# A change to a kernel

A Trainium2 kernel in raw Bass. Each change is traced through the code before it is run; then its result is given, and at the end why.

## The inputs

From the reference program:

~~~python
D_MODEL = 1024
BATCH = 1
SEQ = 1024
DEPTH = 1
N_Q_HEADS = 8
N_KV_HEADS = 2
HEAD_DIM = 64
WINDOW = 128
ATTN_BLOCK = WINDOW
ROPE_THETA = 10000.0
MLSTM_HEADS = 4
MLSTM_HEAD_DIM = 128
MLSTM_CHUNK = 64
CONV_WIDTH = 4
D_FF = -(-8 * D_MODEL // (3 * 256)) * 256
NORM_EPS = 1e-6
ATTN_Q_WIDTH = N_Q_HEADS * HEAD_DIM
ATTN_KV_WIDTH = N_KV_HEADS * HEAD_DIM
MLSTM_WIDTH = MLSTM_HEADS * MLSTM_HEAD_DIM
IN_SPLIT_SIZES = (ATTN_Q_WIDTH, ATTN_KV_WIDTH, ATTN_KV_WIDTH,
                  MLSTM_WIDTH, MLSTM_WIDTH, MLSTM_WIDTH, MLSTM_WIDTH,
                  MLSTM_HEADS, MLSTM_HEADS, D_MODEL, D_MODEL)
IN_WIDTH = sum(IN_SPLIT_SIZES)
RET_HEADS = 8
DSA_HEADS = 8
RET_WIDTH = RET_HEADS * HEAD_DIM
DSA_WIDTH = DSA_HEADS * HEAD_DIM
MIX_WIDTH = RET_WIDTH + DSA_WIDTH
IDX_HEADS = 8
IDX_DIM = 64
TOPK_MAX = 256
RET_CHUNK = 128
Q_BLOCK = 128
D_FF_2 = 2816
CONV_WIDTH_2 = 3
EPS = 1e-6
_drawn_inputs = setup_inputs
def setup_inputs(seed=0):
    out = dict(first_inputs(seed))
    for name, value in second_inputs(seed + 1).items():
        if name != "x":
            out[name + "_2"] = value
    return out
def setup_inputs(seed=0):
    import zlib
    import numpy as np
    out = dict(_drawn_inputs(seed))
    spreads = {}
    factors = {'conv_b': 8.0,
     'attn_sinks': 7.722,
     'mix_norm_post_2': 4.027,
     'ffn_norm_pre_2': 3.753,
     'ffn_norm_post_2': 5.511,
     'conv_b_2': 7.57}
    for name, (base, spread) in spreads.items():
        noise = np.random.default_rng([zlib.crc32(name.encode()), seed]).standard_normal(out[name].shape)
        drawn = base * np.exp(spread * noise) if base else spread * noise
        out[name] = __import__('jax').numpy.asarray(drawn.astype(out[name].dtype))
    for name, factor in factors.items():
        out[name] = (out[name] * factor).astype(out[name].dtype)
    return out
~~~

## The kernel

This version passes the check below. Parts that the changes do not touch are left out, as marked.

~~~python
import itertools
import numpy as np
from contextlib import ExitStack
import concourse.bass as bass
from concourse import mybir
F32 = mybir.dt.float32
R32 = mybir.dt.float32r
I32 = mybir.dt.int32
ALU = mybir.AluOpType
ACT = mybir.ActivationFunctionType
AX = mybir.AxisListType
P = 128
SEQ = 1024
D = 1024
TB = SEQ // P
# ... lines 16 to 20 left out
QH, KVH, HD = 8, 2, 64
# ... lines 22 to 32 left out
class Chain:
# ... lines 34 to 40 left out
    def note(self, ins):
        ins.then_inc(self.sem, 1)
        self.k += 1
# ... lines 44 to 46 left out
        at = self.base + self.k
# ... lines 48 to 64 left out
        at = self.cursor
# ... lines 66 to 71 left out
    core.cursor = min(core.cursor, at)
# ... lines 73 to 90 left out
    one = cst["ones"][:, 0:1]
    one = one if len(x.shape) == 2 else one.unsqueeze(2)
    return nc.gpsimd.tensor_tensor(out, x, one.to_broadcast(list(x.shape)), ALU.mult)
def in_chunks(eng, round_, chain=None, per=0):
# ... lines 95 to 101 left out
class Opening:
# ... lines 103 to 105 left out
        self.core, self.nc, self.loads, self.rest = core, core.nc, loads, rest
# ... lines 107 to 142 left out
        nc, ps = self.nc, self.core.ps
# ... lines 144 to 169 left out
    def vector(self, dve, split):
        nc, modc, ps, col = self.nc, self.modc, self.core.ps, self.col
        chain = Chain(dve, self.own)
# ... lines 173 to 175 left out
        for n in range(2 * KD):
# ... lines 177 to 185 left out
            else:
                ins = nc.vector.scalar_tensor_tensor(self.acc[:, j, :], self.wt[:, k, :], col("c")[:, k:k + 1], self.acc[:, j, :], ALU.mult, ALU.add)
# ... lines 188 to 239 left out
    def gpsimd(self, pool):
        nc, ms, rs = self.nc, self.ms, self.rs
        pool.wait_ge(self.const_got, 16 * len(self.loads))
        for half in range(2):
            at = slice(4 * half, 4 * half + 4)
# ... lines 245 to 256 left out
        self.core, self.wt, self.acc, self.modc, self.cst, self.col = core, wt, acc, modc, cst, col
# ... lines 258 to 294 left out
class Angles:
# ... lines 296 to 302 left out
    def reduce(self, dve, chain):
# ... lines 304 to 307 left out
        for part in self.zeros:
            chain.note(nc.vector.memset(part, 0.0))
        chain(nc.vector.tensor_copy(self.posf[:, :], self.pos[:, :]))
        for t in range(TB):
            chain.note(nc.vector.tensor_scalar(self.ang[:, t, :], self.cst["inv_freq"], self.posf[:, t:t + 1], None, ALU.mult))
# ... lines 313 to 324 left out
    def sines(self, act):
        act.wait_ge(self.reduced, 1)
        for half in range(2):
            part = slice(half * HD // 2, (half + 1) * HD // 2)
# ... lines 329 to 331 left out
def rows_phase(core, stage, h, wv, chunks, cos, sin, cst, late, ahead):
    nc = core.nc
    with ExitStack() as scope:
# ... lines 335 to 345 left out
        width = [sum(b - a for a, b in ch["cols"]) for ch in chunks]
# ... lines 347 to 362 left out
        with nc.Block() as block:
            @block.sync
            def _(sp):
                def weights(c):
                    for k in range(KD):
# ... lines 368 to 370 left out
                        for a, b in chunks[c]["cols"]:
# ... lines 372 to 435 left out
            def _(dve):
# ... lines 437 to 443 left out
                for n, (c, t) in enumerate(items):
# ... lines 445 to 453 left out
                    for q, (at, heads, *_) in enumerate(ropes):
                        cs = slice(at, at + heads * HD)
# ... lines 456 to 469 left out
                    for q, (at, heads, outs) in enumerate(ropes):
                        for head, to in outs(heads):
                            cs = slice(at + head * HD, at + head * HD + (heads * HD if len(outs(heads)) == 1 else HD))
                            o = slice(to, to + cs.stop - cs.start)
# ... lines 474 to 483 left out
            def _(act):
                def split(c):
                    for k in range(KD):
                        act.wait_ge(raw_got[k], 16 * sum(len(ch["cols"]) for ch in chunks[:c + 1]))
# ... lines 488 to 523 left out
        self.core, self.nc, self.raw, self.w, self.src, self.h = core, core.nc, raw, w, src, h
# ... lines 525 to 539 left out
        self.core, self.nc, self.cst, self.if_rows, self.b_i, self.b_f = core, core.nc, cst, if_rows, b_i, b_f
# ... lines 541 to 596 left out
        for q, at in enumerate(LANES):
# ... lines 598 to 613 left out
def window_phase(core, at, h, wv, qT, kT, v, sink, yaT, taps, conv_bias, qkT, soT, gates_of, cst):
    nc, lay = core.nc, core.lay
    n_qk, n_o = 2 * MH, MH
    M, U = n_qk + n_o, 2 * TB
# ... lines 618 to 632 left out
    ps = lambda j: core.ps[:, 2 * j:2 * j + 2, :].rearrange("p b n -> p (b n)")
    column = lambda m: OFF_MQK + m * P if m < n_qk else OFF_MO + (m - n_qk) * P if m < M else OFF_GA
    with nc.Block() as block:
# ... lines 636 to 651 left out
        def _(pe):
# ... lines 653 to 666 left out
            def scores(u):
# ... lines 668 to 670 left out
                for q in range(4):
                    pair, base = (4 * g + q) // 2, HD * (q % 2)
                    rows = slice(base, base + HD)
# ... lines 674 to 833 left out
def recurrent_phase(core, at, h, wv, wba, wbm, qT, kT, v, R, gcol, dec, yaT, soT, w_norm, ya, ym, mT, spill, next_w, cst):
    nc, lay = core.nc, core.lay
    E, KB = MD + 1, MH
    STEPS, EVERY, M = 2 * KD * KD, 12, 2 * KD
# ... lines 838 to 861 left out
    with nc.Block() as block:
# ... lines 863 to 900 left out
        def _(pool):
# ... lines 902 to 918 left out
            for st in range(STEPS):
# ... lines 920 to 932 left out
        def _(pe):
# ... lines 934 to 991 left out
            def branches(i):
                m, hf = i // 2, i % 2
                tok = slice(hf * HALF, (hf + 1) * HALF)
# ... lines 995 to 1005 left out
            for st in range(STEPS):
# ... lines 1007 to 1020 left out
        def _(dve):
# ... lines 1022 to 1037 left out
            def carry(n):
                dve.wait_ge(inter_done, n + 1)
                dve.wait_ge(state_done, n + 1)
                for hd in range(MH):
                    moved = nc.vector.scalar_tensor_tensor(state[:, hd, :], state[:, hd, :], dec[:, n + hd * TB:n + hd * TB + 1],
                                                           head_at(UPDATE, hd), ALU.mult, ALU.add)
                    (chain if hd == MH - 1 else chain.note)(moved)
                dve.sem_inc(state_ready, 1)
            def numerators(n):
                dve.wait_ge(intra_done, n + 1)
                dve.wait_ge(inter_out, n * MH + MH)
                for a, b in enumerate(INTRA):
                    two = core.ps[:, b, 0:2 * E].rearrange("p (h e) -> p h e", e=E)
                    (chain if a else chain.note)(nc.vector.tensor_tensor(num[:, 2 * a:2 * a + 2, :], two, num[:, 2 * a:2 * a + 2, :], ALU.add))
# ... lines 1052 to 1074 left out
            def gated(n):
                dve.wait_ge(h_turned, n + 1)
                for hd in range(MH):
# ... lines 1078 to 1080 left out
                    (chain if hd == MH - 1 else chain.note)(moved)
                dve.sem_inc(y_out, 1)
            def ya_low(k):
                tok = slice(0, SEQ)
                dve.wait_ge(ya_hi, k + 1)
                nc.vector.tensor_tensor(ya(k, tok).lo, yaT[:, k, :], ya(k, tok).hi.bitcast(F32), ALU.subtract).then_inc(ya_lo, 1)
            def ym_low(k):
                tok = slice(0, SEQ)
# ... lines 1089 to 1113 left out
            for i in range(M):
# ... lines 1115 to 1118 left out
                chain.note(nc.vector.tensor_tensor(g[:, :], g[:, :], core.ps[:, banks + 1, :], ALU.mult))
# ... lines 1120 to 1123 left out
        def _(act):
# ... lines 1125 to 1154 left out
            for st in range(STEPS):
# ... lines 1156 to 1168 left out
                if st == EVERY * TB:
                    act.wait_ge(h_ready, TB)
                    for k in range(KB):
                        nc.scalar.activation(ya(k, slice(0, SEQ)).hi, yaT[:, k, :], ACT.Copy).then_inc(ya_hi, 1)
                if st == EVERY * (TB + 1) + 2:
                    act.wait_ge(y_out, TB)
                    for k in range(KB):
                        nc.scalar.activation(ym(k, slice(0, SEQ)).hi, soT[:, k, :], ACT.Copy).then_inc(ym_hi, 1)
            for s in range(M - 1, 2 * M):
                sigmoid(s)
class Up:
    CONV, UNITS = 2, 2
    def __init__(self, core, at, h, wg, wu, spill, late, next_w, conv=None):
        self.core, self.nc, self.h, self.sources, self.spill, self.late, self.conv = core, core.nc, h, (wg, wu), spill, late, conv
# ... lines 1183 to 1253 left out
    def sp(self, sp):
# ... lines 1255 to 1261 left out
        def load(i, s):
            cols = bass.ds(i * (2 * P) + 2 * self.CONV * P, 2 * P)
            sp.dma_start(self.pairs_raw[:, s], self.sources[s][:, :, cols]).then_inc(self.pair_got[s], 16)
        for j in range(2):
            spill(slice(j, j + 1), j + 1, j)
# ... lines 1267 to 1269 left out
        for j in range(2):
            spill(slice(2 + j, 3 + j), 2 + j + 1, j)
# ... lines 1272 to 1295 left out
        at = i * 14 + (7 * s + p + 1)
# ... lines 1297 to 1344 left out
        nc, core, h = self.nc, self.core, self.h
        def first(n, hf, turned=()):
# ... lines 1347 to 1426 left out
    def act(self, act, following):
        nc, y = self.nc, self.y
        def base(i, j, s):
            taps, bias = self.conv
            at = lambda row: slice(i * 2 + (row * 2 * FT + s * FT + j), i * 2 + (row * 2 * FT + s * FT + j) + 1)
# ... lines 1432 to 1457 left out
        for j, (first, end) in enumerate(self.shares()):
# ... lines 1459 to 1551 left out
        chain = Chain(dve, self.own)
# ... lines 1553 to 1565 left out
        def old(i, j, before=lambda: None):
# ... lines 1567 to 1583 left out
        for j, (first, end) in enumerate(self.shares()):
# ... lines 1585 to 1660 left out
class Closing:
    BANKS = [0, 1, 2, 3, 4, 5, 6, 7, 0, 1, 2, 3, 6, 7, 1, 3]
    def __init__(self, core, at, tile, kt, wv, gain, mix, x_dram, out_dram, cst, h=None, h_gain=None, h_shift=None, late_banks=(5, 7, 1, 3), first=(), acts=None, before=None):
        self.core, self.nc, self.tile, self.kt, self.wv, self.gain, self.mix = core, core.nc, tile, kt, wv, gain, mix
# ... lines 1665 to 1669 left out
        self.late_banks, self.first, self.acts, self.before = late_banks, first, acts, before
# ... lines 1671 to 1719 left out
    def parts(self, u):
        k, slot = self.at_step(u)
        wide = slice(slot, slot + (2 if u < self.kt else 1))
# ... lines 1723 to 1800 left out
        first, many = (0, 8) if u < self.kt else (8 + (u - self.kt) // self.kt * 4, 4)
# ... lines 1802 to 1861 left out
    def take(self, dve, i):
        t, c = self.place(i)
        self.product(dve, i)
        part = slice(c * HALF, (c + 1) * HALF)
# ... lines 1866 to 1880 left out
    def value(self, n):
        return self.val[n // KD][n % KD % len(self.val[n // KD])][:, :]
    def low(self, dve, n):
# ... lines 1884 to 1886 left out
        self.nc.vector.tensor_tensor(part.lo, self.value(n), part.hi.bitcast(F32), ALU.subtract).then_inc(self.lo_made, 1)
# ... lines 1888 to 1951 left out
    def shape(self, act, n):
# ... lines 1953 to 1956 left out
        self.nc.scalar.activation(self.value(n), self.core.ps[:, self.turn_bank(n), :], ACT.Identity, scale=self.h_gain[:, k:k + 1],
# ... lines 1958 to 1994 left out
    def norm_roots(self, pool, chain, half):
        nc, at = self.nc, slice(4 * half, 4 * half + 4)
# ... lines 1997 to 1999 left out
    def high(self, pool, n):
        pool.wait_ge(self.val_ready, n + 1)
        self.nc.gpsimd.tensor_scalar(self.h.half(n % KD, n // KD).hi, self.value(n), 1.0, 0.0, ALU.mult, ALU.add).then_inc(self.hi_made, 1)
    def pool(self, pool, ahead=None):
        kt = self.kt
        chain = Chain(pool, self.summed)
# ... lines 2006 to 2009 left out
        for v in range(-2, 2 * kt):
            if v + 2 < 2 * kt:
                self.split_w(pool, kt + v + 2)
            if v == 1:
                self.row_roots(pool, chain, slice(0, 4), 7)
# ... lines 2015 to 2019 left out
        self.row_roots(pool, chain, slice(4, 6), 13)
        self.row_roots(pool, chain, slice(6, 8), 15)
# ... lines 2022 to 2081 left out
def scores_phase(core, stage, closing, h, wv, base, tables, tables_dram, cos, sin, cst, k_hi, k_lo, av, iw, bias, first_raw, first_w):
# ... lines 2083 to 2085 left out
    early = COS = 2 * TB * HD
# ... lines 2087 to 2114 left out
    with nc.Block() as block:
# ... lines 2116 to 2256 left out
        def _(dve):
# ... lines 2258 to 2263 left out
            def rope(n):
# ... lines 2265 to 2283 left out
                chain.note(nc.vector.tensor_tensor(a, src, co, ALU.mult))
                chain.note(nc.vector.tensor_tensor(b[:, :, 0:HD // 2], src[:, :, HD // 2:HD], lo, ALU.mult))
# ... lines 2286 to 2289 left out
            def keys_low(t):
                at = turn_bank(place[S_, t, 0])
                dve.wait_ge(turn_hi, t + 1)
                for j in range(2):
                    ins = nc.vector.tensor_tensor(k_lo[j][:, t * P:(t + 1) * P], core.ps[:, at, j * P:(j + 1) * P],
# ... lines 2295 to 2297 left out
            def add_up(n):
# ... lines 2299 to 2302 left out
                if q:
                    ins = nc.vector.scalar_tensor_tensor(part, src, iw[:, t, q:q + 1], part, ALU.mult, ALU.add)
# ... lines 2305 to 2379 left out
                if n >= 4:
                    act.wait_ge(added, n - 3)
                src = core.ps[:, 4 + 2 * (n % 2):6 + 2 * (n % 2), :].rearrange("p b n -> p (b n)")[:, 0:SPAN[t]]
                nc.scalar.activation(rel[n % 4][:, 0:SPAN[t]], src, ACT.Relu).then_inc(relu_done, 1)
            stage.scalar(act)
            closing.act(act, ahead)
            for t in range(4, TB):
                closing.new_square(act, t)
            act.wait_ge(small_got, 32)
            for k in range(KD):
                nc.scalar.activation(ws.hi[:, k, :], ws_raw[:, k, :], ACT.Copy).then_inc(ws_hi, 1)
            for t in range(4, TB):
                closing.scale_row_late(act, t)
            parts_high(2)
            copies(0)
            copies(1)
            keys_high(0)
            closing.shape(act, KD)
            closing.shape(act, KD + 1)
            copies(2)
            keys_high(1)
            for n in range(KD + 2, KD + 6):
                closing.shape(act, n)
            copies(3)
            closing.shape(act, KD + 6)
            keys_high(2)
            closing.shape(act, KD + 7)
            parts_out(2, 0)
            parts_out(2, 1)
            parts_high(3)
            keys_high(3)
            copies(4)
            copies(5)
            parts_out(3, 0)
            keys_high(4)
            copies(6)
            parts_out(3, 1)
            keys_high(5)
            copies(7)
            keys_high(6)
            keys_high(7)
            for n in range(len(units)):
                relu(n)
                if n < 4 * RH and n % RH == 2:
                    parts_high(4 + n // RH)
                if n < 4 * RH and n % RH in (4, 7):
                    parts_out(4 + n // RH, n % RH // 6)
        @block.gpsimd
        def _(pool):
            def parts_low(t):
                pool.wait_ge(q_hi, t - 1)
                nc.gpsimd.tensor_tensor(q_rows[:, :, 1, :], rr[:, t % 2, :].rearrange("p (h e) -> p h e", e=HD),
                                        q_rows[:, :, 0, :].bitcast(F32), ALU.subtract).then_inc(q_lo, 1)
            stage.gpsimd(pool)
            closing.pool(pool)
            closing.last_roots()
            for k in range(KD):
                pool.wait_ge(ws_hi, k + 1)
                nc.gpsimd.tensor_tensor(ws.lo[:, k, :], ws_raw[:, k, :], ws.hi[:, k, :].bitcast(F32), ALU.subtract).then_inc(ws_lo, 1)
            parts_low(2)
            for n in range(KD, 2 * KD):
                closing.high(pool, n)
            for t in range(3, TB):
                parts_low(t)
            pool.wait_ge(first_got, 16)
            split_tile(nc, pool, passed, first_hi, 1, first_raw[:, :, :], first_w[:, :, :], first_done)
            pool.wait_ge(first_done, 1)
SPAN = [(t + 1) * P for t in range(TB)]
AT = [sum(SPAN[:t]) for t in range(TB)]
PICKED = range(TOPK // P, TB)
NP_ = len(PICKED)
SUMMED = (NP_ - 3, NP_ - 2, NP_ - 1, NP_ - 4)
LONG, SHORT = range(NP_ - 3, NP_), range(NP_ - 3)
BITS = 31
TOP_STEPS = 15
mask_of = lambda masks, j: masks[:, AT[PICKED[j]] - AT[PICKED[0]]:AT[PICKED[j]] - AT[PICKED[0]] + SPAN[PICKED[j]]]
class TopK:
    def __init__(self, core, scope, bias, tops):
        self.core, self.nc, self.bias, self.tops = core, core.nc, bias, tops
        self.cand, self.later, self.fell = (core.sb(scope, n, [P, NP_], I32) for n in ("cand", "later", "fell"))
# ... lines 2460 to 2465 stand in the diff
        self.gt = core.sb(scope, "gt", [P, SEQ], mybir.dt.bfloat16)
        self.masked, self.counted, self.above, self.summed, self.marked, self.signed, self.cut = (core.sem(n) for n in (
            "masked", "counted", "above", "summed", "marked", "signed", "cut"))
    def rows(self, j):
        return self.bias[:, AT[PICKED[j]]:AT[PICKED[j]] + SPAN[PICKED[j]]]
    def span(self, a, j):
        return a[:, 0:SPAN[PICKED[j]]]
    def value(self, a):
        return a[:, :].bitcast(F32)
    def begin(self, dve, chain):
        nc, sign, cnt, need = self.nc, self.sign, self.cnt, self.need
        chain(nc.vector.memset(self.cand[:, :], 1 << (BITS - 1)))
        for j in range(NP_):
            chain(nc.vector.tensor_scalar(self.span(self.gt, j), self.rows(j), 0.0, 0.0, ALU.is_ge, ALU.add, accum_out=cnt[:, j:j + 1]))
        chain(nc.vector.tensor_scalar(sign[:, :], cnt[:, :], TOPK - 0.5, None, ALU.is_ge))
        for j in range(NP_):
            other = float(SPAN[PICKED[j]] - TOPK + 0.5)
            chain(nc.vector.tensor_scalar(need[:, j:j + 1], sign[:, j:j + 1], TOPK - 0.5 - other, other, ALU.mult, ALU.add))
        chain(nc.vector.tensor_copy(self.bar, need[:, :]))
        chain(nc.vector.tensor_scalar(sign[:, :], sign[:, :], 2.0, -1.0, ALU.mult, ALU.add))
        for j in range(NP_):
            nc.vector.tensor_scalar(self.rows(j), self.rows(j), sign[:, j:j + 1], None, ALU.mult).then_inc(self.signed, 1)
    def cut_rows(self, act):
        for j in range(NP_):
            act.wait_ge(self.signed, j + 1)
            high = self.rows(j).bitcast(mybir.dt.bfloat16).rearrange("p (n two) -> p n two", two=2)[:, :, 1:2]
            self.nc.scalar.activation(mask_of(self.tops, j).unsqueeze(2), high, ACT.Copy).then_inc(self.cut, 1)
# ... lines 2493 to 2499 stand in the diff
            if j in group:
                nc.vector.tensor_scalar(mask_of(self.masks, j), self.compared(j, n), at[:, j:j + 1], None, ALU.is_ge).then_inc(self.masked, 1)
        for j in group:
# ... lines 2503 to 2510 stand in the diff
            if n or m:
                act.wait_ge(self.counted, n * len(SUMMED) + m)
            self.nc.scalar.activation(mask_of(self.masks, j), mask_of(self.masks, j), ACT.Copy,
                                      accum_out=self.cnt[:, j:j + 1]).then_inc(self.counted, 1)
    def decide(self, dve, chain, n, group):
# ... lines 2516 to 2525 stand in the diff
        if j == 0:
            chain(nc.vector.tensor_tensor(need[:, :], self.value(self.cand), self.sign[:, :], ALU.mult))
        else:
            dve.wait_ge(self.marked, j)
        nc.vector.tensor_scalar(self.span(self.gt, j), self.rows(j), self.sign[:, j:j + 1], need[:, j:j + 1], ALU.mult, ALU.is_le).then_inc(self.above, 1)
        chain(nc.vector.tensor_scalar(self.span(self.eq, j), self.rows(j), self.sign[:, j:j + 1], need[:, j:j + 1], ALU.mult, ALU.is_equal))
    def sum_above(self, act, j):
        act.wait_ge(self.above, j + 1)
        self.nc.scalar.activation(self.span(self.gt, j), self.span(self.gt, j), ACT.Copy, scale=-FAR, accum_out=self.cnt[:, j:j + 1]).then_inc(self.summed, 1)
    def add_up(self, dve, chain, j):
        e = self.span(self.eq, j)
        chain(self.nc.vector.tensor_tensor_scan(self.span(self.cum, j), e, e, 0.0, ALU.add, ALU.max))
    def choose(self, dve, chain, j):
        nc, e, c, cnt = self.nc, self.span(self.eq, j), self.span(self.cum, j), self.cnt[:, j:j + 1]
        dve.wait_ge(self.summed, j + 1)
        chain(nc.vector.tensor_scalar(cnt, cnt, -1.0 / FAR, float(TOPK - SPAN[PICKED[j]]), ALU.mult, ALU.add))
        chain(nc.vector.scalar_tensor_tensor(e, c, cnt, e, ALU.is_le, ALU.mult))
    def mark(self, dve, j):
        self.nc.vector.scalar_tensor_tensor(self.rows(j), self.span(self.eq, j), FAR, self.span(self.gt, j), ALU.mult, ALU.add).then_inc(self.marked, 1)
class Retention:
    def __init__(self, core, scope, mixT, qT, v_d, k_d, kr, vr, gr, sw, cst):
        self.core, self.nc, self.cst, self.mixT, self.qT = core, core.nc, cst, mixT, qT
        self.v_d, self.k_d, self.kr, self.vr, self.gr, self.sw = v_d, k_d, kr, vr, gr, sw
        self.kc, self.qx = core.sb(scope, "k_turned", [P, 4, P]), core.sb(scope, "q_decayed", [P, 4, P])
        self.sq, self.state = core.sb(scope, "square", [P, RH, HD]), core.sb(scope, "state", [P, 4, 2, HD])
        self.ms = core.sb(scope, "mean_sq", [P, 2, RH])
        self.kr_got, self.vr_got = ([core.sem(f"{n}{j}") for j in range(2)] for n in ("kr_got", "vr_got"))
        (self.kz_done, self.qx_done, self.s_done, self.s_out, self.st_ready, self.o_done, self.o_read,
         self.sq_done, self.sum_ready, self.root, self.rows_ready) = (core.sem(n) for n in (
            "kz_done", "qx_done", "s_done", "s_out", "st_ready", "o_done", "o_read", "sq_done", "sum_ready",
            "root", "rows_ready"))
        self.aged = core.sem("aged")
        self.heads = lambda a: a.rearrange("p (h e) -> p h e", e=HD)
    def pairs(self, h):
        return slice(HD * (h % 2), HD * (h % 2) + HD)
    def load(self, sp, r, spilled):
        if r >= 2:
            sp.wait_ge(self.o_done, r - 1)
        sp.wait_ge(spilled[r % 2], 16 * (r // 2 + 1))
        sp.dma_start(self.kr[:, r % 2, :], self.k_d[0, r * P:(r + 1) * P, :]).then_inc(self.kr_got[r % 2], 16)
        sp.wait_ge(spilled[r % 2], 16 * ((TB + r) // 2 + 1))
        sp.dma_start(self.vr[:, r % 2, :], self.v_d[0, r * P:(r + 1) * P, :]).then_inc(self.vr_got[r % 2], 16)
    def turn_keys(self, pe, r):
        pe.wait_ge(self.kr_got[r % 2], 16 * (r // 2 + 1))
        for j in range(4):
            last = self.nc.tensor.transpose(self.core.ps[:, 3, j * P:(j + 1) * P], self.kr[:, r % 2, j * P:(j + 1) * P], self.cst["ident"])
        return last
    def scores(self, pe, r, turn_out, keys_at):
        pe.wait_ge(turn_out, keys_at + 1)
        if r:
            pe.wait_ge(self.s_out, r)
        for h in range(RH):
            last = self.nc.tensor.matmul(self.core.ps[:, 4 + h % 2, h // 2 * P:(h // 2 + 1) * P], self.kc[self.pairs(h), h // 2, :],
                                         self.qT[self.pairs(h), r // 4, h // 2, r % 4 * P:(r % 4 + 1) * P], start=True, stop=True)
        last.then_inc(self.s_done, 1)
    def outputs(self, pe, r):
        nc, ps, vr = self.nc, self.core.ps, self.heads(self.vr[:, r % 2, :])
        pe.wait_ge(self.kz_done, r + 1)
        pe.wait_ge(self.vr_got[r % 2], 16 * (r // 2 + 1))
        pe.wait_ge(self.st_ready, r + 1)
        if r:
            pe.wait_ge(self.o_read, r)
        for h in range(RH):
            nc.tensor.matmul(ps[self.pairs(h), 7, h // 2 * HD:(h // 2 + 1) * HD], self.heads(self.kr[:, r % 2, :])[:, h, :], vr[:, h, :],
                             start=True, stop=True)
        pe.wait_ge(self.s_out, r + 1)
        pe.wait_ge(self.qx_done, r + 1)
        for j in range(4):
            nc.tensor.matmul(ps[:, 6, j * P:(j + 1) * P], self.qx[:, j, :], self.state[:, j, :, :], start=True, stop=False)
            for a in range(2):
                last = nc.tensor.matmul(ps[:, 6, j * P + a * HD:j * P + (a + 1) * HD], self.sw[:, a, j, :], vr[:, 2 * j + a, :],
                                        start=False, stop=bool(a))
        last.then_inc(self.o_done, 1)
    def turn_outputs(self, pe, r):
        pe.wait_ge(self.rows_ready, r + 1)
        for j in range(4):
            last = self.nc.tensor.transpose(self.core.ps[:, 3, j * P:(j + 1) * P], self.gr[r % 3][:, j * P:(j + 1) * P], self.cst["ident"])
        return last
    def decays(self, pool, r, turned, keys_at):
        nc = self.nc
# ... lines 2606 to 2640 left out
    def gated(self, dve, chain, r, act_read, silu_at):
# ... lines 2642 to 2649 left out
        for a in range(2):
            own, to = self.state[self.pairs(a), :, a, :], self.core.ps[self.pairs(a), 7, 0:4 * HD].rearrange("p (j e) -> p j e", e=HD)
            (chain if a else chain.note)(nc.vector.tensor_tensor(own, own, to, ALU.add))
# ... lines 2653 to 2658 left out
Q_, K_, V_, G_, A_ = range(5)
STEPS_IN = [0, 0] + [1] * 6 + [0] + [1] * 7 + [1, 2, 1, 1, 2, 1, 1, 1] + [1] * TB + [0] * (TB + 1)
STEPS = [sum(STEPS_IN[:n]) for n in range(len(STEPS_IN) + 1)]
assert STEPS[-1] == BITS
# ... lines 2663 to 2665 left out
        self.core, self.nc, self.q_tiles, self.k_parts, self.av, self.bias, self.attT, self.cst = core, core.nc, q_tiles, k_parts, av, bias, attT, cst
# ... lines 2667 to 2692 left out
        for at in range(0, SPAN[t], HALF):
# ... lines 2694 to 2815 left out
def spread_phase(core, h, wv, cos, sin, cst, bias, retention_of, spill, q_rows, q_tiles, tops, sparse_of, first_w, next_w, next_raw, next_first):
# ... lines 2817 to 2821 left out
    with ExitStack() as scope:
        top = TopK(core, scope, bias, tops)
# ... lines 2824 to 2827 left out
        att = sparse_of(top.marked)
# ... lines 2829 to 2837 left out
        for t in range(TB):
            turns += [(K_, t)] + ([(G_, t - 3)] if t >= 3 else [])
        turns += [(G_, TB - 3), (G_, TB - 2), (G_, TB - 1)]
        place = {what: n for n, what in enumerate(turns)}
        roped, rows_no = [0], [0]
        for c, t in items:
            roped.append(roped[-1] + (c in (Q_, K_, A_)))
            rows_no.append(rows_no[-1] + (c != G_))
# ... lines 2846 to 2864 left out
        with nc.Block() as block:
            @block.sync
            def _(sp):
# ... lines 2868 to 2874 left out
                for n in range(N + 1):
# ... lines 2876 to 2887 left out
                    if (c, t) == (V_, 5) or c == G_ and 0 < t < TB - 1:
                        if c == V_:
                            sp.wait_ge(top.masked, TOP_STEPS * len(SUMMED) + 1)
# ... lines 2891 to 2897 left out
            def _(pe):
# ... lines 2899 to 2954 left out
                def bank_free(n):
                    last = n - 3 if items[n][0] != A_ else n - 2
                    if n >= 3:
                        if items[last][0] in (V_, G_):
# ... lines 2959 to 2965 left out
                for n, (c, t) in enumerate(items):
                    if c == Q_ or t > 1 or (c, t) == (A_, 0):
                        bank_free(n)
                    elif t == 0:
                        bank_free(n)
                        if c == G_:
                            bank_free(n + 1)
                    if c == G_ and t == 0:
# ... lines 2974 to 2981 left out
                    elif c == G_ and t == 1:
                        ret.outputs(pe, 0)
                        ret.scores(pe, 1, turn_out, place[K_, 1])
                    elif c == G_:
# ... lines 2986 to 2988 left out
                        if t >= 3:
                            turn_free((G_, t - 3))
# ... lines 2991 to 2994 left out
                        ret.scores(pe, t, turn_out, place[K_, t])
                        steps(n, 5, KD)
                    elif c == A_:
                        if t == 0:
                            steps(n, 0, 2)
                            bank_free(n + 1)
                            steps(n + 1, 0, 2)
                            pair(n, 2, 3)
                        if t < 3:
                            turn_free((G_, TB - 3 + t))
                            ret.turn_outputs(pe, TB - 3 + t).then_inc(turned, 1)
                        if t == 0:
                            ret.outputs(pe, TB - 1)
                            pair(n, 3, KD)
                        if t >= 2:
                            attending(n, t)
                    elif c == Q_ and t == 0:
                        steps(0, 0, 2)
                        steps(1, 0, 2)
                        pair(0, 2, KD - 2)
                        steps(0, KD - 2, KD)
                        steps(1, KD - 2, KD)
                    elif t > 1:
                        steps(n, 0, KD)
                    elif t == 0:
                        steps(n, 0, 3)
                        bank_free(n + 1)
                        steps(n + 1, 0, 3)
                        pair(n, 3, 5)
                        if c == K_:
                            turn_free(items[n - 2])
                            turn_rows(n - 2).then_inc(turned, 1)
                        pair(n, 5, KD)
                        if c == K_:
                            turn_free(items[n - 1])
                            turn_rows(n - 1).then_inc(turned, 1)
                    if c == Q_ and t > 1:
                        turn_free(items[n - 2])
                        turn_rows(n - 2).then_inc(turned, 1)
                for u in range(LATE, TB * RH):
                    unit(u)
                    if u in (16, 20):
                        turn_parts(TB - 2 + (u == 20))
                    if u == 23:
                        pe.wait_ge(dve_read, roped[N])
                    if u in SUMS_AFTER:
                        att.turn_sums(pe, SUMS_AFTER[u])
                for half in range(2):
                    att.values(pe, TB * RH - 2, half)
                att.turn_sums(pe, TB - 1)
            @block.vector
            def _(dve):
                chain = Chain(dve, own)
                ret.begin(dve, chain)
                top.begin(dve, chain)
                def rope(n):
                    c, t = items[n]
                    product(dve, n)
                    src = core.ps[:, bank(n), :].rearrange("p (h e) -> p h e", e=HD)
                    row_slot_free(dve, n)
                    if roped[n]:
                        dve.wait_ge(rr_ready, roped[n])
                    a, b = (x.rearrange("p (h e) -> p h e", e=HD) for x in (rr[:, rows_no[n] % 2, :], turned_by[:, :]))
                    co = cos[:, t:t + 1, :].to_broadcast([P, RH, HD])
                    lo = sin[:, t:t + 1, 0:HD // 2].to_broadcast([P, RH, HD // 2])
                    hi = sin[:, t:t + 1, HD // 2:HD].to_broadcast([P, RH, HD // 2])
                    chain.note(nc.vector.tensor_tensor(a, src, co, ALU.mult))
                    chain.note(nc.vector.tensor_tensor(b[:, :, 0:HD // 2], src[:, :, HD // 2:HD], lo, ALU.mult))
                    chain(nc.vector.tensor_tensor(b[:, :, HD // 2:HD], src[:, :, 0:HD // 2], hi, ALU.mult))
                    dve.sem_inc(dve_read, 1)
                    if c == A_:
                        nc.vector.tensor_tensor(a, a, b, ALU.add).then_inc(rr_ready, 1)
                def beside(n):
                    if n and items[n - 1][0] in (Q_, K_, A_):
                        rope(n - 1)
                    elif n and items[n - 1][0] == G_:
                        ret.gated(dve, chain, items[n - 1][1], act_read, TB + items[n - 1][1] + 1)
                for n in range(N + 1):
                    for at, s in enumerate(range(STEPS[n], STEPS[n + 1])):
                        top.compare(dve, chain, s, LONG)
# ... lines 3075 to 3080 stand in the diff
                        if s == BITS - 1:
                            top.decide(dve, chain, s, SHORT)
                    if n == A_ * TB + 4:
                        att.maximum(dve, chain, 0)
                        att.maximum(dve, chain, 1)
                    if STEPS[n] == STEPS[n + 1]:
                        beside(n)
                    if n < N and items[n][0] == G_:
                        ret.decay(dve, items[n][1])
                    r = n - 1 - G_ * TB
                    if 0 <= r < TB:
                        ret.scaled(dve, r)
                    j = n - A_ * TB - 1
                    first, second = EARLY[j + 1] if j + 1 in EARLY else ((), ())
                    beside_scan, beside_marks, at_end = (first, second[0:1], second[1:]) if first else (second[0:1], second[1:], ())
                    for u in beside_scan[0:1]:
                        att.rows_of(dve, chain, u)
                    if j in range(NP_):
                        top.add_up(dve, chain, j)
                    for u in beside_scan[1:]:
                        att.rows_of(dve, chain, u)
                    if j in range(NP_):
                        top.choose(dve, chain, j)
                        top.mark(dve, j)
                    for u in beside_marks:
                        att.rows_of(dve, chain, u)
                    if j == -1:
                        dve.wait_ge(turned, place[G_, TB - 3] + 1)
                    if j + 1 in range(NP_):
                        top.above_at(dve, chain, j + 1)
                    for u in at_end:
                        att.rows_of(dve, chain, u)
                for u in range(LATE, TB * RH):
                    att.rows_of(dve, chain, u)
                    if SUMS_AFTER.get(u, 3) < 3:
                        att.scaled(dve, SUMS_AFTER[u])
                att.taken(dve, TB - 1)
            @block.gpsimd
            def _(pool):
                def add_turned(n):
                    pool.wait_ge(dve_read, roped[n + 1])
                    a = rr[:, rows_no[n] % 2, :]
                    nc.gpsimd.tensor_tensor(a, a, turned_by[:, :], ALU.add).then_inc(rr_ready, 1)
                def lows(c, first=0, last=KD):
                    for k in range(first, last):
                        n = c * KD + k
                        pool.wait_ge(hi_done, n + 1)
                        nc.gpsimd.tensor_tensor(w.lo[:, k, :], raw[:, n % 4, :], w.hi[:, k, :].bitcast(F32), ALU.subtract).then_inc(lo_done, 1)
                pool.sem_inc(hi_done, 2)
                pool.sem_inc(lo_done, 2)
                lows(Q_, 2)
                for c in (Q_, K_):
                    for t in range(TB - 2):
                        add_turned(c * TB + t)
                    lows(c + 1, 0, 4)
                    add_turned(c * TB + TB - 2)
                    lows(c + 1, 4, KD)
                    add_turned(c * TB + TB - 1)
                lows(G_)
                for r in range(TB):
                    ret.decays(pool, r, turned, place[K_, r])
                    if r:
                        ret.age(pool, r - 1)
                        ret.roots(pool, r - 1)
                lows(A_)
                ret.age(pool, TB - 1)
                ret.roots(pool, TB - 1)
                for t in range(TB):
                    n = A_ * TB + t + 1
                    pool.wait_ge(q_hi, t + 1)
                    nc.gpsimd.tensor_tensor(q_rows[:, :, 1, :], rr[:, (rows_no[n - 1]) % 2, :].rearrange("p (h e) -> p h e", e=HD),
                                            q_rows[:, :, 0, :].bitcast(F32), ALU.subtract).then_inc(q_lo, 1)
                pool.wait_ge(top.marked, NP_)
                pool.wait_ge(next_got, 16)
                split_tile(nc, pool, passed, next_hi, 1, next_raw, next_first, next_done)
                for t in range(TB):
                    att.widen(pool, t)
                pool.wait_ge(next_done, 1)
            @block.scalar
            def _(act):
# ... lines 3161 to 3184 left out
                def gates(n):
                    t = items[n][1]
                    product(act, n)
                    if t >= 3:
                        act.wait_ge(turned, place[G_, t - 3] + 1)
                    nc.scalar.activation(ret.gr[t % 3][:, :], core.ps[:, n % 3, :], ACT.Silu).then_inc(act_read, 1)
                highs(0, 2, KD)
                top.cut_rows(act)
                for n in range(N):
                    c, t = items[n]
                    if c == G_:
# ... lines 3196 to 3198 left out
                        if t >= 3:
                            turn_done((G_, t - 3))
# ... lines 3201 to 3203 left out
                    elif c == A_ and t < 3:
                        turn_done((G_, TB - 3 + t))
# ... lines 3206 to 3210 left out
                    if (c, t) == (G_, TB - 1):
                        gates(n)
                    for s in range(STEPS[n], STEPS[n + 1]):
                        top.count(act, s)
# ... lines 3215 to 3223 left out
                    if c == G_ and t < TB - 1:
# ... lines 3225 to 3242 left out
                    if first and j in range(NP_):
                        top.sum_above(act, j)
                    for u in second[1:]:
                        att.probs_of(act, u)
                    if not first and j in range(NP_):
                        top.sum_above(act, j)
# ... lines 3249 to 3263 left out
    out, at = {}, 0
# ... lines 3265 to 3268 left out
def block_kernel(nc, dram, out, const_names, ret_names):
    tile_of = lambda w: w.rearrange("a (k p) n -> p (a k) n", p=P)
    wide_of = lambda names: sum(w for _, w in names)
    blk = lambda t: slice(t * P, (t + 1) * P)
    whole = lambda heads: [(0, 0)]
    H, FREE, X = 7.5, 7.5 + 64, 7.5 + 160
    with ExitStack() as ctx:
        core = Core(nc, dram)
        core.ps = ctx.enter_context(nc.psum_tensor("psum", [P, 8, 512], F32))
# ... lines 3278 to 3282 left out
        cols = core.sb(ctx, "cols", [P, wide_of(small_layouts())])
        ones = core.sb(ctx, "ones", [P, P])
        pos, bif, sink = core.sb(ctx, "pos", [P, TB], I32), core.sb(ctx, "bif", [MH, 2]), core.sb(ctx, "sink", [P, 2, 4])
# ... lines 3286 to 3290 left out
        by_name = views(cols, small_layouts())
# ... lines 3292 to 3298 left out
        early, last = 136, wide_of(const_names) - HD // 2
        opening = Opening(core, dict(x=(FREE + 98, FREE + 120), xT=(FREE + 36.5, FREE + 16), wt=H + 32, acc=FREE),
                          [(pos[:, :], dram["pos"]), (cols[:, :], dram["cols"]), (consts[:, 0:early], dram["consts"][:, 0:early]),
                           (consts[:, last:], dram["consts"][:, last:])],
                          [(consts[:, early:last], dram["consts"][:, early:last]), (bif[:, :], dram["bif"]), (sink[:, :, :], dram["sink"])],
# ... lines 3304 to 3307 left out
        rows_phase(core, opening, h, w_in, [
            dict(cols=[(OFF_KV, OFF_MQK), (OFF_IF, OFF_GA)],
# ... lines 3310 to 3313 left out
            dict(cols=[(OFF_QA, OFF_KV)], ropes=[(0, QH, whole)], turned=4, out=lambda t: qT[:, :, blk(t)]),
            dict(cols=[(OFF_MV, OFF_MO)], copies=[(0, 4 * MD, lambda t: v_rows[:, t, :, 0:MD], ACT.Copy, 1.0)]),
# ... lines 3316 to 3322 left out
        window_phase(core, dict(raw=FREE + 98, w=w_tiles, y=FREE + 106, sc=FREE + 114, pr=FREE + 122, pT=FREE + 130, mask=FREE + 32.5), h, w_in,
                     qT, kT, v, sink, yaT, col("conv_w"), col("conv_b"), qkT, soT,
                     lambda: Gates(core, [FREE + a for a in (122, 126, 130, 32.5, 62, 61.25)], if_rows, bif[:, 0:1], bif[:, 1:2], cst,
                                   lane, R, gcol, dec, v_rows[:, :, :, MD:MD + 1]), cst)
# ... lines 3327 to 3329 left out
        recurrent_phase(core, dict(raw=FREE + 98, w=w_tiles, wb_raw=FREE + 32.5, wb=FREE + 52.5, sg=(FREE + 62, FREE + 134.25), work=FREE + 122, sq=FREE + 52.5),
                        h, w_in, tile_of(dram["w_branch_attn"]), tile_of(dram["w_branch_mlstm"]), qkT[:, 0:4, :], qkT[:, 4:8, :], v_rows, R, gcol, dec,
                        yaT, soT, col("mlstm_norm_w"), lambda k, tok: Pair(yaT_hi[k][:, tok], yaT_lo[:, k, tok]),
                        lambda k, tok: Pair(ymT_hi[:, k, tok], ymT_lo[:, k, tok]), mT,
                        nc.dram_tensor("gates_kept", [2 * KD, P, HALF], F32, kind="Internal").ap(), tile_of(dram["w_out"])[:, 0, :], cst)
# ... lines 3335 to 3420 left out
def kernel(**inputs):
# ... lines 3422 to 3430 left out
    arrays["cols"] = _np.concatenate([given[n].reshape(-1, 128).T for n, _ in small_layouts()], axis=1)
# ... lines 3432 to 3441 left out
~~~

## The check

Each version is built for the chip and then run in the instruction-level simulator with its race detector on. The run must end, and the outputs must be finite and agree with the reference within bounds. A version can fail by a data race, a semaphore race, a deadlock, NaN or inf, wrong values, a read of memory that it has not written, or a refusal by the build. The simulator fills memory that was never written with NaN and refuses most reads of bytes that still belong to an earlier tile.

## Change 1, to the kernel above

~~~diff
--- before.py
+++ after.py
@@ -2460,6 +2460,7 @@
         self.sign, self.cnt, self.need = (core.sb(scope, n, [P, NP_]) for n in ("sign", "cnt", "need"))
         self.bar = core.ps[:, 7, 4 * HD:4 * HD + NP_]
         self.below = core.ps[:, 7, 5 * HD:5 * HD + NP_].bitcast(I32)
+        self.after = core.ps[:, 7, 6 * HD:6 * HD + NP_].bitcast(I32)
         at = core.cursor
         self.masks = core.sb(scope, "masks", [P, sum(SPAN[t] for t in PICKED)], mybir.dt.bfloat16)
         self.eq, self.cum = (core.lay(at / 1024 + 4 * n, name, [P, SEQ]) for n, name in enumerate(("eq", "cum")))
@@ -2493,7 +2494,7 @@
     def compared(self, j, n):
         return mask_of(self.tops, j) if n < TOP_STEPS else self.rows(j)
     def compare(self, dve, chain, n, group):
-        nc, at, cols = self.nc, self.value(self.cand), slice(group.start, group.stop)
+        nc, at = self.nc, self.value(self.cand)
         if n == 0 and group is LONG:
             dve.wait_ge(self.cut, NP_)
         for j in SUMMED:
@@ -2503,8 +2504,13 @@
             if j not in SUMMED:
                 chain.note(nc.vector.tensor_scalar(mask_of(self.masks, j), self.compared(j, n), at[:, j:j + 1], 0.0, ALU.is_ge, ALU.add,
                                                    accum_out=self.cnt[:, j:j + 1]))
+    def early(self, n):
+        return n < STEPS[G_ * TB] - 2
+    def trial(self, n):
+        return self.cand if n == BITS - 1 else self.after if self.early(n) else self.later
+    def next_trials(self, dve, chain, n):
         if n < BITS - 1:
-            chain.note(nc.vector.tensor_scalar(self.later[:, cols], self.cand[:, cols], 1 << (BITS - 2 - n), None, ALU.bitwise_or))
+            chain.note(self.nc.vector.tensor_scalar(self.trial(n)[:, :], self.cand[:, :], 1 << (BITS - 2 - n), None, ALU.bitwise_or))
     def count(self, act, n):
         for m, j in enumerate(SUMMED):
             act.wait_ge(self.masked, n * len(SUMMED) + (m + 1))
@@ -2516,10 +2522,10 @@
         nc, cols = self.nc, slice(group.start, group.stop)
         dve.wait_ge(chain.sem, chain.base + chain.k)
         dve.wait_ge(self.counted, n * len(SUMMED) + (len(LONG) if group is LONG else len(SUMMED)))
-        early = n < STEPS[G_ * TB] - 2
+        early = self.early(n)
         fell = self.below if early else self.fell
         chain(nc.vector.tensor_tensor(fell[:, cols], self.cnt[:, cols], (self.bar if early else self.need)[:, cols], ALU.is_lt))
-        chain(nc.vector.scalar_tensor_tensor(self.cand[:, cols], fell[:, cols], BITS - 1 - n, (self.later if n < BITS - 1 else self.cand)[:, cols],
+        chain(nc.vector.scalar_tensor_tensor(self.cand[:, cols], fell[:, cols], BITS - 1 - n, self.trial(n)[:, cols],
                                              ALU.logical_shift_left, ALU.bitwise_xor))
     def above_at(self, dve, chain, j):
         nc, need = self.nc, self.need
@@ -3075,6 +3081,7 @@
                         if s:
                             top.decide(dve, chain, s - 1, SHORT)
                         top.compare(dve, chain, s, SHORT)
+                        top.next_trials(dve, chain, s)
                         if at == 0:
                             beside(n)
                         top.decide(dve, chain, s, LONG)
~~~

### Trace

1. The diff by hunk.
- `TopK.__init__`: a new view `self.after = core.ps[:, 7, 6 * HD:6 * HD + NP_]` as int32, in PSUM bank 7.
- `compare`: drops `cols`, and drops the per-group write of `self.later[:, cols]`.
- New `early(n)`, `trial(n)` and `next_trials(dve, chain, n)`. The last writes all columns of `trial(n)` from `cand`.
- `decide`: `early` comes from the method, and the second tensor operand becomes `self.trial(n)[:, cols]`.
- `spread_phase`: `top.next_trials(dve, chain, s)` is called after `compare(s, SHORT)`.

2. Sizes and indices. `PICKED = range(TOPK // P, TB)`. With `TOPK_MAX = 256` for 1024 tokens this is range(2, 8), so `NP_` = 6, `LONG` = 3..5 and `SHORT` = 0..2. In bank 7, `bar` has fp32 columns 256..261, `below` has 320..325 and `after` has 384..389. Each is 24 bytes and starts on a 4-byte boundary. Column 389 is below 512, so the view fits the bank. The printed retention state product uses columns 0..255 of bank 7. There is no overlap of bytes among these.

3. Which trips use PSUM? `STEPS[G_ * TB]` is `STEPS[24]`. The first 24 entries of `STEPS_IN` sum to 0 + 6 + 0 + 7 + 10 = 23. `early(n)` is therefore n < 21. Trips 0..20 use `after`, trips 21..29 use `later`, and trip 30 uses `cand`. The total of 31 agrees with the assert on `BITS`.

4. Is each trial written before it is read? For s = 0, `compare(0, LONG)` and `compare(0, SHORT)` run, then `next_trials(0)` writes `after[:, 0:6] = cand | 1<<29`. `decide(0, LONG)` then reads `after[:, 3:6]`. At s = 1, `decide(0, SHORT)` reads `after[:, 0:3]` before `next_trials(1)` overwrites it. The begin-time candidate is 1<<30, as `BITS - 1` is 30. The value is the same one that the removed line made for each group, because SHORT's `cand` has been decided through s-1 when `next_trials(s)` runs.

5. The middle switch. At s = 21, `decide(20, SHORT)` takes `trial(20)`, which is `after`, and `early(20)` is true, so it takes `below`. `next_trials(21)` then writes all six columns of `later`, and `decide(21, LONG)` reads `later[:, 3:6]`. At s = 22, `decide(21, SHORT)` reads `later[:, 0:3]`. No column is read from the name that was not written.

6. The end. At s = 30, `n < BITS - 1` is false and nothing is written. `decide(30, LONG)` and `decide(30, SHORT)` use `cand`, as before. The shift is `BITS - 1 - 30` = 0, so the last bit is flipped where the row fell. That matches the old expression.

7. Does moving the write leave a same-engine hazard? The Trainium skill's page on VectorE says that the drain does not make a read after a write safe without a wait. `next_trials` is counted by `chain.note`, and `decide` begins with `dve.wait_ge(chain.sem, chain.base + chain.k)`, which covers it. `cand` was last written through `chain(...)` in the preceding decides. The body of `Chain.__call__` is left out, but successive dependent lines such as the `fell` write and its consumer rest on that call waiting. The write over `after` follows its last reader in `decide(s - 1, SHORT)`, also a `chain(...)` call. This ordering holds.

8. Does the new access to bank 7 meet TensorE? The last `after` read is `decide(20, SHORT)` at step 21, in item 22 (`STEPS[22]` = 21). The first printed bank 7 matmul of this phase is `ret.outputs(pe, 0)` at G_, t = 1, item 25. It waits for `st_ready`; the body that increments it is left out. `below` is read by the same late instruction and `bar` just before it, so the window is not lengthened. No collision follows from the printed lines.

9. Are the operands legal? `next_trials` reads `cand` in SBUF and writes int32 to PSUM. The element is 4 bytes, which the write rule accepts. The comparison in `decide` reads `cnt` from SBUF and `bar` from PSUM: one PSUM input. The last instruction is
`scalar_tensor_tensor(self.cand[:, cols], fell[:, cols], BITS - 1 - n, self.trial(n)[:, cols], ...)`.
For n = 0, `fell` is `self.below`, which is `core.ps[:, 7, 320:326]`, and `trial(0)` is `self.after`, which is `core.ps[:, 7, 384:390]`. The scalar is an immediate. Both tensor inputs are in PSUM. Previously the second was `later`, made by `core.sb`, hence SBUF.

10. What does that mean for the chip? The Trainium skill's PSUM page states that a VectorE instruction may take at most one tensor input from PSUM, and that given two the chip reads the second as zeros without an error. The exceptions are pointer scalars and the match-value pairs; neither is this instruction. It is emitted for n = 0..20 in both groups, on every schedule. If it ran with that behaviour, `cand` after trip 0 would be `fell << 30` with no trial bits, so thresholds would be destroyed and the selection of keys would be wrong.

11. Which form comes first? The operand placement is static and known when the instruction is built, and it breaks a stated rule of the engine. A refusal by the build comes before any simulated value. The skill does not say that the builder checks this; its account of zeros without an error leaves wrong values as the alternative. Ordering, columns and bit arithmetic all closed in steps 4 to 8. The certain fault is the pair of PSUM inputs in `decide`. The forecast is a refusal by the build over an operand placement the hardware does not allow, with wrong values as the second possibility.

Verdict before the run: the build refuses it (chance of passing: 7 in 100).

### Result

The version was refused by the build.

~~~text
AssertionError: scalar_tensor_tensor: in0 and in1 cannot both be in PSUM; an instruction reads at most one non-scalar input from PSUM (copy one to SBUF first)
  line 3382, in block_kernel: spread_phase(core, h, w_in_2, cos, sin, cst2, bias,
  line 3051, in spread_phase: @block.vector
  line 3087, in _: top.decide(dve, chain, s, LONG)
  line 2528, in decide: chain(nc.vector.scalar_tensor_tensor(self.cand[:, cols], fell[:, cols], BITS - 1 - n, self.trial(n)[:, cols],
~~~

## Trying a fix

Step 9 found this fault: `in0` is `fell`, here `self.below`, and `in1` is `self.trial(n)`, here `self.after`, refused at line 2528. The change set out to place early trials in PSUM, so the comparison result must be the operand in SBUF.

~~~diff
--- before.py
+++ after.py
@@ -2524,5 +2524,5 @@
         dve.wait_ge(self.counted, n * len(SUMMED) + (len(LONG) if group is LONG else len(SUMMED)))
         early = self.early(n)
-        fell = self.below if early else self.fell
+        fell = self.fell
         chain(nc.vector.tensor_tensor(fell[:, cols], self.cnt[:, cols], (self.bar if early else self.need)[:, cols], ALU.is_lt))
         chain(nc.vector.scalar_tensor_tensor(self.cand[:, cols], fell[:, cols], BITS - 1 - n, self.trial(n)[:, cols],
~~~

Each instruction of `decide` now reads at most one tensor from PSUM: `bar` in the comparison, `after` in the update. `fell` already exists as int32 in SBUF with all six columns, and chained calls order its writes and reads, so no space or count changes. A bank 7 ordering fault hidden by the refusal remains possible, but `after` is last read at trip 20, before the printed retention products, so a pass is likely. Chance of passing: 90 in 100.

The patched version passed the check.

The run confirms that moving `fell` to SBUF removes the refusal, and that all six columns of `after` in bank 7 and the single write in `next_trials` give accepted values with no reported race; the patched version was not run on a chip. The patch cures the fault. It gives up the early comparison result's place in PSUM, so `self.below` is left unused. Placing `trial(n)` in `self.later` would also leave one PSUM input. That chained calls order `fell` rests on the left-out body of `Chain`.

## Why change 1 failed

The Trainium skill's PSUM page allows a VectorE instruction only one tensor input from PSUM, and the builder enforces the same rule for `scalar_tensor_tensor`.

In the kernel before the change, `fell` was also in PSUM in the early trips. The second input was then `self.later`, which `core.sb` places in SBUF. In the other trips `fell` was `self.fell`, also in SBUF, so the pair never had two inputs in PSUM.

On a chip. The build refuses this version, so no program exists and nothing reaches a chip.

The trace in hindsight. The forecast was right. Step 9 decided it, by naming the two tensor inputs in PSUM, and step 10 supplied the rule; both hold.

Step 2 takes `TOPK` from `TOPK_MAX`; its definition is not printed. Step 7 rests on the left-out body of `Chain`.

The result settles step 11's doubt, whether the builder checks the placement. The patched version keeps `after` and `next_trials` and passes without a reported race, which supports steps 4 to 8, the bank 7 timing of `after` included.

To carry over. When a change moves a tensor input of a VectorE instruction into PSUM, list the memory of each of its tensor inputs, pointer scalars aside, for every value the selecting conditions can take, since another input may already be in PSUM in the same trips.
